# A change to a kernel

A Trainium2 kernel in Tile. Each change is traced through the code before it is run; then its result is given, and at the end why.

## The inputs

From the reference program:

~~~python
D_MODEL = 1024
BATCH = 1
SEQ = 512
DEPTH = 1
N_META = 16
SSM_WIDTH = D_MODEL // 2
SSM_GROUP = 16
SSM_GROUPS = SSM_WIDTH // SSM_GROUP
SSM_STATE = 64
MLSTM_WIDTH = D_MODEL // 2
MLSTM_HEADS = 4
MLSTM_HEAD_DIM = MLSTM_WIDTH // MLSTM_HEADS
MLSTM_CHUNK = 64
QK_CONV = 4
FFN_DIM = 2816
FFN_CONV = 3
NORM_EPS = 1e-6
PAD_LOG_INPUT_GATE = -1e4
IN_WIDTHS = (SSM_WIDTH, MLSTM_WIDTH, MLSTM_WIDTH, MLSTM_WIDTH, MLSTM_WIDTH, MLSTM_HEADS, MLSTM_HEADS, D_MODEL, D_MODEL)
IN_SPLITS = tuple(int(s) for s in np.cumsum(IN_WIDTHS)[:-1])
N_IN = int(sum(IN_WIDTHS))
HEAD_DIM = 64
N_HEADS = D_MODEL // HEAD_DIM
N_MOBA = N_HEADS // 4
N_FOX = (N_HEADS - N_MOBA) // 2
N_DIL = N_HEADS - N_MOBA - N_FOX
N_ALIBI = N_MOBA + N_DIL
MOBA_BLOCK = 256
MOBA_TOPK = 3
MOBA_QCHUNK = 32
FOX_QBLOCK = 128
DIL_PAIRS = ((128, 1), (512, 4), (2048, 16))
DIL_BLOCK = 128
D_FF = 4 * D_MODEL
QKV_COLS = 3 * D_MODEL
FOX_GATE_COLS = N_FOX * HEAD_DIM
W_MOBA = N_MOBA * HEAD_DIM
EPS = 1e-6
def setup_inputs(seed=0):
    out = dict(first_inputs(seed))
    for name, value in second_inputs(seed + 1).items():
        if name != "x":
            out[name + "_2"] = value
    return out
def setup_inputs(seed=0):
    import zlib
    import numpy as np
    out = dict(_drawn_inputs(seed))
    spreads = {}
    factors = {'g_mix_post': 3.292,
     'ssm_lambda_re': 8.0,
     'b_qk_conv': 4.444,
     'g_head_norm': 3.896,
     'g_ffn_pre': 3.214,
     'g_ffn_post': 4.757,
     'b_ffn_conv': 4.746,
     'attn_norm_2': 5.109,
     'b_forget_2': 3.489,
     'q_gain_2': 8.0,
     'k_gain_2': 8.0,
     'out_gain_2': 6.346,
     'mlp_norm_2': 4.356}
    for name, (base, spread) in spreads.items():
        noise = np.random.default_rng([zlib.crc32(name.encode()), seed]).standard_normal(out[name].shape)
        drawn = base * np.exp(spread * noise) if base else spread * noise
        out[name] = __import__('jax').numpy.asarray(drawn.astype(out[name].dtype))
    for name, factor in factors.items():
        out[name] = (out[name] * factor).astype(out[name].dtype)
    return out
~~~

## The kernel

This version passes the check below. Parts that the changes do not touch are left out, as marked.

~~~python
import math
from contextlib import ExitStack
import numpy as np
import concourse.bass as bass
import concourse.tile as tile
from concourse import mybir
from concourse._compat import with_exitstack
F = mybir.dt.float32
R = mybir.dt.float32r
I32 = mybir.dt.int32
AF = mybir.ActivationFunctionType
OP = mybir.AluOpType
PSUM = bass.MemoryType.PSUM
D = 1024
L = 528
S = 512
HF = 258
# ... lines 18 to 31 left out
def layout(i):
# ... lines 33 to 37 left out
    def cols(a):
# ... lines 39 to 82 left out
    o["wo1"] = tiles(i["w_out"][0])
# ... lines 84 to 100 left out
    mult = ((off <= 128).astype(int) + (off % 4 == 0) + (off % 16 == 0)) * (off >= 0)
# ... lines 102 to 108 left out
class Core:
    def __init__(self, tc, ctx, I, O, dbg=False):
        self.dbg = dbg
        self.wpx, self.wi = None, 0
        self.tc, self.nc, self.I, self.O, self.ctx = tc, tc.nc, I, O, ctx
        nc = tc.nc
        self.cp = ctx.enter_context(tc.tile_pool(name="const", bufs=1))
        self.wp = ctx.enter_context(tc.tile_pool(name="weights", bufs=2))
        self.xp = ctx.enter_context(tc.tile_pool(name="xn", bufs=1))
        self.sp = ctx.enter_context(tc.tile_pool(name="small", bufs=2))
        self.sp.tile([128, 8], F, name="pad", bufs=1)
        self.ones = self.cp.tile([128, 1], F, name="ones")
        nc.vector.memset(self.ones, 1.0)
        self.vec = self.cp.tile([128, NVEC], F, name="vec")
        nc.scalar.dma_start(self.vec, I["vec"])
        warm = self.cp.tile([128, 1], F, name="warm")
        nc.scalar.activation(warm, self.ones, AF.Square)
        self.idn = self.cp.tile([128, 128], F, name="idn")
        nc.gpsimd.memset(self.idn, 1.0)
        nc.gpsimd.affine_select(self.idn, self.idn, pattern=[[1, 128]], compare_op=OP.is_equal, fill=0.0,
                                base=0, channel_multiplier=-1)
        self.xh = self.xp.tile([128, 8, L], R, name="xh")
        self.xl = self.xp.tile([128, 8, L], R, name="xl")
        self.x2h, self.x2l = (x.rearrange("p k n -> p (k n)")[:, : 8 * S].rearrange("p (k n) -> p k n", n=S)
                              for x in (self.xh, self.xl))
    def v(self, name, c=0, n=1, p=128):
        b = VEC[name][0]
        return self.vec[:p, b + c : b + c + n]
    def split_w(self, src, n, eng=None, parts=None):
        nc = self.nc
        self.wi += 1
        wp = self.wpx if self.wpx is not None and self.wi % 2 else self.wp
        raw = self.wp.tile([128, 1024], F, name="wr", tag="wr", bufs=3)
        dst = raw[:, :n]
        nc.sync.dma_start(dst if len(src.shape) == 2 else dst.rearrange("p (m k) -> p m k", m=src.shape[1]), src)
        hi, lo = parts or (wp.tile([128, 1024], R, name=nm, tag=nm, bufs=2) for nm in ("wh", "wl"))
        nc.scalar.copy(hi[:, :n], raw[:, :n])
        (eng or nc.vector).tensor_sub(lo[:, :n], raw[:, :n], hi[:, :n].bitcast(F))
        return hi.rearrange("p (k m) -> p k m", m=128), lo.rearrange("p (k m) -> p k m", m=128)
    def mm3(self, outs, w, kt, xh, xl, first=True, last=True, order=None):
        hi, lo = w
        order = order or range(kt)
        for k in order:
            for t, (a, x) in enumerate(((hi, xh), (hi, xl), (lo, xh))):
                for p, o in enumerate(outs):
                    self.mm = self.nc.tensor.matmul(o, a[:, k, :], x(k, p), start=first and k == order[0] and t == 0,
                                                    stop=last and k == order[-1] and t == 2)
# ... lines 156 to 171 left out
    def tok_rstd(self, ps, acc, starts, scale=1.0 / D, spin=None):
        nc, n = self.nc, len(starts)
        for i, a in enumerate(acc):
            last = self.tok_sum(ps, a, starts, i == 0, i == len(acc) - 1)
            if spin is not None and spin[i]:
                self.spin(*spin[i], last)
        return self.tok_finish(ps, n, scale)
    def tok_sum(self, ps, a, starts, first, last):
        for j, s in enumerate(starts):
            ins = self.nc.tensor.matmul(ps[:, j : j + 1], a[:, s : s + 128], self.ones, start=first and j == 0,
                                        stop=last, skip_group_check=True)
        return ins
    def tok_finish(self, ps, n, scale=1.0 / D):
        nc = self.nc
        v = self.sp.tile([128, n], F, name="ms", tag=f"ms{n}")
        nc.vector.tensor_scalar(v, ps[:, :n], scale, EPS, op0=OP.mult, op1=OP.add)
        return self.rsqrt(v, n)
    def bcast_cols(self, cols, placed):
        for j, o in placed:
            ins = self.nc.tensor.transpose(o, cols[:, j : j + 1].to_broadcast([128, 128]), self.idn)
        return ins
    def spin(self, ps, n, after=None):
        with self.tc.issue_after(after.ins) if after is not None else ExitStack():
            for _ in range(n):
                self.nc.tensor.matmul(ps[:, :128], self.idn, self.idn, start=True, stop=True, skip_group_check=True)
    def exp_small(self, x, n):
# ... lines 198 to 203 left out
        nc.vector.tensor_scalar(k, xc, 1.4426950408889634, 12582912.0, op0=OP.mult, op1=OP.add)
        nc.vector.tensor_scalar_add(k, k, -12582912.0)
        r = t("ex_r")
        nc.vector.scalar_tensor_tensor(r, k, -0.693359375, xc, op0=OP.mult, op1=OP.add)
        nc.vector.scalar_tensor_tensor(r, k, 2.12194440e-4, r, op0=OP.mult, op1=OP.add)
        p = t("ex_p")
        nc.vector.tensor_scalar_mul(p, r, 1.0 / 5040)
        for c in (720, 120, 24, 6, 2, 1):
            nc.vector.scalar_tensor_tensor(p, p, 1.0 / c, r, op0=OP.add, op1=OP.mult)
        e = t("ex_e", I32)
        nc.vector.tensor_scalar(e, k, 127.0, 8388608.0, op0=OP.add, op1=OP.mult)
        o = t("ex_o")
        nc.vector.scalar_tensor_tensor(o, p, 1.0, e.bitcast(F), op0=OP.add, op1=OP.mult)
        return o
HEADTOK = (14, 270)
def mixer(c):
    nc, tc, I = c.nc, c.tc, c.I
    V, A, P = nc.vector, nc.scalar, nc.gpsimd
    xh, xl = c.xh, c.xl
    with ExitStack() as ctx:
# ... lines 224 to 226 left out
        for t, base in ((c.m4, 0), (c.mB, -112)):
            P.memset(t, 0.0)
            P.affine_select(t, t, pattern=[[1, 128]], compare_op=OP.is_ge, fill=NEG, base=base, channel_multiplier=-1)
        pd, pm = c.pd, c.pm
        def dense_ps():
            return pd.tile([128, 2, 512], F, name="d", tag="d")
        def misc():
            return pm.tile([128, 512], F, name="m", tag="m")
        hp = ctx.enter_context(tc.tile_pool(name="heads", bufs=1))
# ... lines 236 to 238 left out
        ssm = Ssm(c, hp, fs, misc, dr)
        with tc.tile_pool(name="xin", bufs=7, side="right") as xi:
            xts = []
            wgh = Mlstm.gate_weights(c, hp)
            for k in range(8):
                xt = xi.tile([128, L], F, name="xt")
                nc.sync.dma_start(xt, I["hT"][k])
                if k == 7:
                    w0 = c.split_w(I["w1"][0], 1024)
                xts.append(xt)
                A.activation(xh[:, k], xt, AF.Copy, scale=c.v("g_mix_pre", k))
                V.scalar_tensor_tensor(xl[:, k], xt, c.v("g_mix_pre", k), xh[:, k].bitcast(F),
                                       op0=OP.mult, op1=OP.subtract)
            parts = []
            for k in range(8):
                sq = xi.tile([128, L], F, name="sq", tag="sq" if k % 2 else f"acc{k}", bufs=2 if k % 2 else 1)
                A.activation(sq, xts[k], AF.Square)
                if k % 2:
                    V.tensor_add(parts[-1], parts[-1], sq)
                else:
                    parts.append(sq)
            cols = c.tok_rstd(misc(), parts, (0, 128, 256, 384, 400))
        rstd = mp.tile([128, L], F, name="rstd")
        rst2 = mp.tile([128, 2, HF], F, name="rst2")
        pa, pb = misc(), misc()
        c.bcast_cols(cols, [(0, pa[:, 0:128]), (1, pa[:, 128:256]), (2, pa[:, 256:384])])
        c.bcast_cols(cols, [(2, pb[:, 0:128]), (3, pb[:, 128:256]), (4, pb[:, 144:272])])
        A.copy(rstd[:, 0:256], pa[:, 0:256])
        A.copy(rstd[:, 256:528], pb[:, 0:272])
        A.copy(rst2[:, 0], pa[:, 14:272])
        A.copy(rst2[:, 1], pb[:, 14:272])
        rstd2v = rstd.rearrange("p (a b) -> p a b", a=2)
        def proj_full(idx, w=None):
            w = w or c.split_w(I["w1"][idx], 1024)
            ps = dense_ps()
            c.mm3([ps[:, 0, :264], ps[:, 1, :264]], w, 8,
                  lambda k, p: xh[:, k, 264 * p : 264 * p + 264], lambda k, p: xl[:, k, 264 * p : 264 * p + 264])
            return ps
        def proj_part(src, n=1024, a=None, b=None):
            w = c.split_w(src, n)
            ps = dense_ps()
            if a is None:
                fa = lambda k, p: xh[:, k, HEADTOK[p] : HEADTOK[p] + HF]
                fb = lambda k, p: xl[:, k, HEADTOK[p] : HEADTOK[p] + HF]
            else:
                fa, fb = (lambda k, p: a[:, k, p]), (lambda k, p: b[:, k, p])
            c.mm3([ps[:, 0, :HF], ps[:, 1, :HF]], w, n // 128, fa, fb)
            return ps
        fs2 = fctx.enter_context(tc.tile_pool(name="front2", bufs=1))
        ssm.fs2 = fs2
        ml = Mlstm(c, hp, misc, rstd, proj_full, proj_part, rst2)
# ... lines 290 to 292 left out
        coeffs, first, root = ssm.coeffs(), ml.proj(0), c.root
        for m in range(4):
            with tc.high_priority():
                w = c.split_w(I["w1"][m], 1024) if m else w0
# ... lines 297 to 306 left out
        for m in range(4):
            next(first, None)
# ... lines 309 to 315 left out
        first = ml.proj(1)
        ssm.kernel(0)
        ssm.kernel(1)
        ml.rows(fs2)
        for m in range(4):
            next(first, None)
# ... lines 322 to 330 left out
        for _ in first:
# ... lines 332 to 335 left out
        ybh = bp.tile([128, 4, 2, HF], R, name="ybh")
        ybl = bp.tile([128, 4, 2, HF], R, name="ybl")
        cctx = ctx.enter_context(ExitStack())
        ml.cp = cctx.enter_context(tc.tile_pool(name="core", bufs=1))
# ... lines 340 to 343 left out
        ya = hp.tile([128, 2, 4, 2, HF], R, name="ya", tag="A17")
        yah, yal = ya[:, 0], ya[:, 1]
        mgh = hp.tile([128, 8, 2, HF], R, name="mgh", tag="B18")
        mgl = [None] * 8
        def glu():
            yas = yield from ssm.back(yp)
            for m in range(4):
                for p in range(2):
                    t = yas[:, m, HEADTOK[p] : HEADTOK[p] + HF]
                    A.copy(yah[:, m, p], t)
                    V.tensor_sub(yal[:, m, p], t, yah[:, m, p].bitcast(F))
            yield
            for m in range(4):
                ps = proj_part(I["wglu"][m], 512, yah, yal)
                sg = yp.tile([128, 2, HF], F, name="sg", tag="sg", bufs=2)
                A.activation(sg, ps[:, :, :HF], AF.Sigmoid)
                for p, n in ((0, 256), (1, HF)):
                    t = yas[:, m, HEADTOK[p] : HEADTOK[p] + n]
                    V.tensor_mul(t, t, sg[:, p, :n])
                yield
            for m in range(4):
                for p in range(2):
                    t = yas[:, m, HEADTOK[p] : HEADTOK[p] + HF]
                    A.copy(yah[:, m, p], t)
                    V.tensor_sub(yal[:, m, p], t, yah[:, m, p].bitcast(F))
        def merge(m):
            sig = []
            for j in range(2):
                ps = proj_part(I["w1"][20 + 2 * m + j])
                own = m == 0 or m == 1 and j == 0
                sg = (gp if own else hp).tile([128, 2, HF], F, name=f"sg{j}", tag=f"sig{m}{j}" if own else "sig",
                                              bufs=1 if own else 7)
                V.tensor_mul(sg, ps[:, :, :HF], rst2)
                A.activation(sg, sg, AF.Sigmoid)
                sig.append(sg)
            yield
            for j, (a, b) in enumerate(((yah, yal), (ybh, ybl))):
                ps = proj_part(I["wab"][m, j], 512, a, b)
                V.tensor_mul(sig[j], ps[:, :, :HF], sig[j])
            P.tensor_add(sig[0], sig[0], sig[1])
            A.copy(mgh[:, m], sig[0])
            mgl[m] = hp.tile([128, 2, HF], R, name="mgl", tag="qkv", bufs=11)
            V.tensor_sub(mgl[m], sig[0], mgh[:, m].bitcast(F))
        side = glu()
        weave([ml.core(0, ybh, ybl), ml.proj(2)])
        weave([ml.core(1, ybh, ybl), ml.proj(3)])
        pipe = [merge(m) for m in range(8)]
        weave([ml.core(2, ybh, ybl)], side, pipe[:2], limit=3, skip=1)
        weave([ml.core(3, ybh, ybl)], side, pipe[2:4])
        for _ in side:
            pass
        for m in range(9):
            if 3 < m < 8:
                next(pipe[m])
            if m:
                for _ in pipe[m - 1]:
                    pass
        yctx.close()
        cctx.close()
        bctx.close()
        rp = c.ctx.enter_context(tc.tile_pool(name="resid", bufs=1, side="right"))
        c.x1 = y = rp.tile([128, 8, 2, HF], F, name="x1")
# ... lines 406 to 447 stand in the diff
    while live or once:
        for g in list(live):
            if next(g, live) is live:
                live.remove(g)
        skip -= 1
        if side is not None and limit > 0 and skip < 0:
            next(side, None)
            limit -= 1
        if once:
            next(once.pop(0))
class SumSq:
    def __init__(self, c, pool, n, count, eng=None, direct=1):
        self.c, self.pool, self.n, self.count, self.k, self.direct = c, pool, n, count, 0, direct
        self.eng = eng or c.nc.gpsimd
        self.parts = []
    def add(self, y, a=1):
        c = self.c
        if self.k == 0:
            sq = self.pool.tile([128, self.n], F, name="nacc", tag="nacc", bufs=1)
        elif self.direct > 1 and self.k >= self.count - self.direct:
            sq = self.pool.tile([128, self.n], F, name="ndir", tag="tab", bufs=3)
        else:
            sq = self.pool.tile([128, self.n], F, name="nsq", tag="nsq", bufs=2)
        c.nc.scalar.activation(sq if a == 1 else sq.rearrange("p (a b) -> p a b", a=a), y, AF.Square)
        if self.k == 0 or self.k >= self.count - self.direct:
            self.parts.append(sq)
        else:
            self.eng.tensor_add(self.parts[0], self.parts[0], sq)
        self.k += 1
class PostNorm(SumSq):
    def __init__(self, c, pool, n, count=8, eng=None, direct=1):
        super().__init__(c, pool, n, count, eng, direct)
    def finish(self, ps, outs, scale=1.0 / D, spins=(0, 0, 0), idle=None):
        c = self.c
        n = self.n
        starts = (0, 128, 256, 384) if n == 512 else (0, 128, 256, 384, 388)
        rs = outs() if callable(outs) else None
        first = outs[0] if rs is None else rs
        cols = c.tok_rstd(ps, self.parts, starts, scale, [(first, k) for k in spins[2 - len(self.parts) : 2]])
        if n == 512:
            last = c.bcast_cols(cols, [(j, first[:, 128 * j : 128 * j + 128]) for j in range(4)])
        else:
            c.bcast_cols(cols, [(0, first[:, 0:128]), (1, first[:, 128:256]), (2, first[:, 256:384])])
            last = c.bcast_cols(cols, [(j, outs[1][:, s - 256 : s - 128]) for j, s in ((2, 256), (3, 384), (4, 388))])
        if idle is not None:
            c.spin(idle, spins[2], last)
        return first
class PreNorm(SumSq):
    def __init__(self, c, pool, n, g, direct=1):
        super().__init__(c, pool, n, 8, direct=direct)
        self.g = g
    def part(self, k, x, a=slice(0, 2)):
        c, nc = self.c, self.c.nc
        if self.n == S:
            h, l = (t[:, k].rearrange("p (a b) -> p a b", a=2)[:, a] for t in (c.x2h, c.x2l))
        else:
            h, l = (t[:, k].rearrange("p (a b) -> p a b", a=2)[:, a, :HF] for t in (c.xh, c.xl))
        nc.scalar.activation(h, x[:, a], AF.Copy, scale=c.v(self.g, k))
        nc.vector.scalar_tensor_tensor(l, x[:, a], c.v(self.g, k), h.bitcast(F), op0=OP.mult, op1=OP.subtract)
    def split(self, k, x):
        self.part(k, x)
        self.add(x, 2)
    def finish(self, ps, starts):
        return self.c.tok_rstd(ps, self.parts, starts)
class Ssm:
    def __init__(self, c, pool, front, misc, dram):
        self.c, self.ss, self.misc, self.dr = c, front, misc, dram
        self.hp = pool
        ss = front
        self.rb = ss.tile([128, 2, G, GH], F, name="ssm_b", tag="t4", bufs=2)
        self.rc = ss.tile([128, 2, G, GH], F, name="ssm_c")
        self.CA = pool.tile([128, G, 9, GH], F, name="CA", tag="B18")
        self.X = pool.tile([128, 2, G, NCH], F, name="X", tag="A17")
        self.Yi = pool.tile([128, G, NCH], F, name="Yi")
        self.AR = pool.tile([128, 2, 2, G], F, name="AR")
        self.U, self.ws, self.tm = {}, {}, {}
    def pads(self):
        ss, dram = self.ss, self.dr
        z = ss.tile([GH, 8, 112], F, name="z", tag="t4", bufs=2)
        self.c.nc.vector.memset(z, 0.0)
        self.kd = []
        for i in range(4):
            kd = dram.tile([GH, 8, 240], F, name="kd", tag=f"kd{i}", bufs=1)
            self.c.nc.scalar.dma_start(kd[:, :, :112], z)
            self.kd.append(kd)
    def load(self):
        nc, I = self.c.nc, self.c.I
        nc.sync.dma_start(self.rb.rearrange("p a g h -> p a (g h)"), I["ssm"][:, 0:2])
        nc.sync.dma_start(self.rc.rearrange("p a g h -> p a (g h)"), I["ssm"][:, 2:4])
    def t32(self, nm, n=G, dt=F):
        return self.ss.tile([128, n], dt, name=nm, tag=f"sm{n}", bufs=13)
    def coeffs(self):
        c, nc, ss = self.c, self.c.nc, self.ss
        V, A = nc.vector, nc.scalar
# ... lines 542 to 550 left out
        V.tensor_scalar(k, th, 1.0 / (2 * math.pi), 12582912.0, op0=OP.mult, op1=OP.add)
# ... lines 552 to 555 left out
        V.scalar_tensor_tensor(r, k, -c1, th, op0=OP.mult, op1=OP.add)
        V.scalar_tensor_tensor(r, k, -c2, r, op0=OP.mult, op1=OP.add)
        V.scalar_tensor_tensor(r, k, -c3, r, op0=OP.mult, op1=OP.add)
# ... lines 559 to 571 left out
        for lo, n in ((1, 1), (2, 2), (4, 4)):
            br = pr[:, lo : lo + 1].to_broadcast([128, n, G]) if n > 1 else pr[:, lo : lo + 1]
            bi = pi[:, lo : lo + 1].to_broadcast([128, n, G]) if n > 1 else pi[:, lo : lo + 1]
            xr, xi = pr[:, 1 : 1 + n], pi[:, 1 : 1 + n]
            yr, yi = pr[:, lo + 1 : lo + 1 + n], pi[:, lo + 1 : lo + 1 + n]
            m1 = ss.tile([128, 4, G], F, name="m1", tag="cm", bufs=2)
            V.tensor_mul(yr, xr, br)
# ... lines 579 to 581 left out
            V.tensor_mul(yi, xr, bi)
# ... lines 583 to 622 left out
    def powers(self):
        V = self.c.nc.vector
        t = self.fs2.tile([128, 2, 9, G], F, name="cpow", tag="ws", bufs=2)
# ... lines 626 to 628 left out
    def table(self, eng, out, tmp, x1, x2, p1, p2, gs, e0, ne):
# ... lines 630 to 633 left out
        def pb(p):
            return p[:, e0 : e0 + ne, gs : gs + n].rearrange("p e g -> p g e").unsqueeze(3).to_broadcast(shp)
        eng.tensor_tensor(tmp, xb(x2), pb(p2), op=OP.mult)
        eng.tensor_tensor(out, xb(x1), pb(p1), op=OP.mult)
        eng.tensor_tensor(out, out, tmp, op=OP.add)
    def load_u(self, m, u):
        nc = self.c.nc
        U = self.U[m] = self.hp.tile([128, 8, NCH], F, name="U", tag="qkv", bufs=11)
# ... lines 642 to 644 left out
    def prep(self, m):
        c, nc, ss, misc = self.c, self.c.nc, self.ss, self.misc
        V, A = nc.vector, nc.scalar
# ... lines 648 to 651 left out
        ws = self.fs2.tile([128, 8, 128], F, name="ws", tag="ws", bufs=2)
        for q in range(2):
            ps = misc()
# ... lines 655 to 657 left out
            A.copy(ws[:, 4 * q : 4 * q + 4].rearrange("p g m -> p (g m)"), ps)
        self.ws[m] = ws
    def inputs(self, m):
        c, nc, misc = self.c, self.c.nc, self.misc
        A = nc.scalar
        gs, U, ws = 8 * m, self.U[m], self.ws[m]
        for q in range(2):
            ps = misc()
            for j in range(4):
                nc.tensor.matmul(ps[:, NCH * j : NCH * j + NCH], ws[:, 4 * q + j], U[:, 4 * q + j],
                                 start=True, stop=True)
            g0 = gs + 4 * q
            A.copy(self.X[:, 0, g0 : g0 + 4].rearrange("p g c -> p (g c)"), ps[:, : 4 * NCH])
# ... lines 671 to 676 left out
    def kernel(self, m):
        c, nc, ss, misc = self.c, self.c.nc, self.ss, self.misc
        V, A, P = nc.vector, nc.scalar, nc.gpsimd
        gs = 8 * m
        U = self.U[m]
# ... lines 682 to 684 left out
        for q in range(2):
            ps = misc()
# ... lines 687 to 689 left out
            A.copy(kt[:, 4 * q : 4 * q + 4].rearrange("p g x -> p (g x)"), ps[:GH])
# ... lines 691 to 699 left out
    def intra(self, m):
        nc, misc, A = self.c.nc, self.misc, self.c.nc.scalar
        gs, U, tm = 8 * m, self.U[m], self.tm.pop(m)
        for q in range(2):
            ps = misc()
# ... lines 705 to 707 left out
            A.copy(self.Yi[:, gs + 4 * q : gs + 4 * q + 4].rearrange("p g c -> p (g c)"), ps[:, : 4 * NCH])
    def recur(self):
        P, X = self.c.nc.gpsimd, self.X
        for k in range(1, NCH - 1):
            a = self.hp.tile([128, 2, 2, G], F, name="ra", tag="ra", bufs=2)
            b = self.hp.tile([128, 2, G], F, name="rb", tag="rb", bufs=2)
            P.tensor_tensor(a, self.AR, X[:, :, :, k - 1].unsqueeze(1).to_broadcast([128, 2, 2, G]), op=OP.mult)
            P.tensor_tensor(b, a[:, 0], a[:, 1, ::-1], op=OP.add)
            P.tensor_tensor(X[:, :, :, k], X[:, :, :, k], b, op=OP.add)
    def back(self, yp):
        c, nc, misc = self.c, self.c.nc, self.misc
        V, A = nc.vector, nc.scalar
# ... lines 720 to 740 left out
class Mlstm:
# ... lines 742 to 744 left out
    def __init__(self, c, pool, misc, rstd, proj_full, proj_part, rst2):
        self.c, self.hd, self.misc, self.rstd, self.rst2 = c, pool, misc, rstd, rst2
        self.proj_full, self.proj_part = proj_full, proj_part
        self.ready = {}
    @staticmethod
    def gate_weights(c, hd):
        nc = c.nc
        V, A = nc.vector, nc.scalar
        raw = hd.tile([128, 8, 8], F, name="wgr")
        nc.scalar.dma_start(raw.rearrange("p k m -> p (k m)"), c.I["wg"])
        hi = c.wp.tile([128, 8, 128], R, name="wgh", tag="wh", bufs=2)
        V.memset(hi.bitcast(F), 0.0)
        for d, s in ((0, 4), (32, 0)):
            A.copy(hi[:, :, d : d + 4], raw[:, :, s : s + 4])
            V.tensor_sub(hi[:, :, 64 + d : 68 + d], raw[:, :, s : s + 4], hi[:, :, d : d + 4].bitcast(F))
        return hi
    def gates(self):
        c, nc, hd, misc = self.c, self.c.nc, self.hd, self.misc
        V, A, P = nc.vector, nc.scalar, nc.gpsimd
        hi = self.wgh
        pg = misc(), misc()
        for k in range(8):
            for x in (c.xh, c.xl):
                for p in range(2):
                    nc.tensor.matmul(pg[p][:, :264], hi[:, k], x[:, k, 264 * p : 264 * p + 264],
                                     start=k == 0 and x is c.xh, stop=k == 7 and x is c.xl)
        self.f = f = hd.tile([4, L], F, name="f", tag="qkv", bufs=11)
        self.li = li = hd.tile([4, L], F, name="li", tag="qkv", bufs=11)
        for r, d in ((f, 0), (li, 32)):
            for p in range(2):
                rv = r[:, 264 * p : 264 * p + 264]
                A.copy(rv, pg[p][64 + d : 68 + d, :264])
                with c.tc.issue_after(c.root.ins):
                    V.tensor_add(rv, rv, pg[p][d : d + 4, :264])
    def rows(self, fs2):
        c, nc, hd, misc = self.c, self.c.nc, self.hd, self.misc
        V, A, P = nc.vector, nc.scalar, nc.gpsimd
        def row(nm):
            return hd.tile([4, L], F, name=nm, tag="h2", bufs=3)
        f, li = (fs2.tile([4, L], F, name=nm, tag="sa", bufs=2) for nm in ("f2", "li2"))
        V.tensor_mul(f, self.f, self.rstd[0:4])
        V.tensor_mul(li, self.li, self.rstd[0:4])
        V.tensor_scalar_add(f, f, c.v("bg_f", 0, 1, 4))
        V.tensor_scalar_add(li, li, c.v("bg_i", 0, 1, 4))
        lf = c_log_sigmoid(c, row, f, L)
        B = hd.tile([4, L], F, name="B", tag="qkv", bufs=11)
        V.tensor_tensor_scan(B, lf, lf, 0.0, op0=OP.add, op1=OP.bypass)
        V.tensor_sub(li, li, B)
        cm = hd.tile([4, L], F, name="cm")
        V.tensor_tensor_scan(cm, li, li, 0.0, op0=OP.max, op1=OP.max)
        V.tensor_add(B, B, cm)
        V.tensor_scalar_mul(cm, cm, -1.0)
        self.nM = cm
        ps = misc()
        for i in range(5):
            s = self.SS[i]
            n = min(128, L - s)
            nc.tensor.transpose(ps[:n, 4 * i : 4 * i + 4], li[:, s : s + n], c.idn[:4, :4])
            t = self.TS[i]
            nc.tensor.transpose(ps[:, 32 + 4 * i : 36 + 4 * i], B[:, t : t + 128], c.idn[:4, :4])
        self.Ac = hd.tile([128, 5, 4], F, name="Ac")
        acf = self.Ac.rearrange("p i h -> p (i h)")
        A.copy(acf[:, :16], ps[:, :16])
        A.copy(acf[:16, 16:20], ps[:16, 16:20])
        self.em = hd.tile([128, 5, 4], F, name="em")
        A.activation(self.em.rearrange("p i h -> p (i h)"), ps[:, 32:52], AF.Exp, scale=-1.0)
# ... lines 811 to 815 left out
    def conv(self, ps, ch, out):
        c, nc, hd = self.c, self.c.nc, self.hd
        V, A, P = nc.vector, nc.scalar, nc.gpsimd
# ... lines 819 to 824 left out
        for i in (2, 1, 0):
            V.scalar_tensor_tensor(y, cv[:, i : i + L], c.v("w_qk", 4 * ch + i), y, op0=OP.mult, op1=OP.add)
        A.activation(out, y, AF.Silu)
    def proj(self, h):
        c, nc, hd = self.c, self.c.nc, self.hd
        V, A = nc.vector, nc.scalar
# ... lines 831 to 836 left out
        ps = self.proj_full(6 + 4 * h)
# ... lines 838 to 841 left out
        ps = self.proj_part(c.I["w1"][7 + 4 * h])
        sg = hd.tile([128, 2, HF], F, name="so", tag="sig", bufs=7)
        self.last = V.tensor_mul(sg, ps[:, :, :HF], self.rst2)
        A.activation(sg, sg, AF.Sigmoid)
        self.ready[h] = (q, k, v, sg)
    def core(self, h, ybh, ybl):
        c, nc, hd, cp, misc = self.c, self.c.nc, self.hd, self.cp, self.misc
        V, A = nc.vector, nc.scalar
        q, k, v, sg = self.ready[h]
        Vt = self.Vt
        pa, pb = misc(), misc()
        for i in range(4):
            nc.tensor.transpose(pa[:, 128 * i : 128 * i + 128], v[:, 128 * i : 128 * i + 128], c.idn)
        nc.tensor.transpose(pb[:16, :128], v[:, 512:528], c.idn)
        A.copy(Vt[:, 0:4, 0:128], pa.rearrange("p (i m) -> p i m", m=128))
        A.copy(Vt[:16, 4, 0:128], pb[:16, :128])
# ... lines 858 to 860 left out
        pa, pb = misc(), misc()
        nc.tensor.matmul(pa, row, self.nM[:, :512], start=True, stop=True)
        nc.tensor.matmul(pb[:, :128], row, self.nM[:, 400:528], start=True, stop=True)
        A.copy(nb[:, :512], pa)
        A.copy(nb[:, 512:], pb[:, 112:128])
        V.tensor_add(nm[:, :512].rearrange("p (a b) -> p a b", a=4), pa.rearrange("p (a b) -> p a b", a=4),
                     self.m4.unsqueeze(1).to_broadcast([128, 4, 128]))
        V.tensor_add(nm[:16, 512:], pb[:16, :128], self.mB)
# ... lines 869 to 871 left out
        for i in range(5):
# ... lines 873 to 879 left out
            for a, b in (((0, 264), (264, 528)) if i == 0 else ((0, w),)):
                ps = misc()
# ... lines 882 to 887 left out
        na, nb2 = misc(), misc()
# ... lines 889 to 903 left out
        r = hd.tile([128, 5], F, name="rr", tag="c5", bufs=8)
# ... lines 905 to 910 left out
        V.tensor_scalar(w2, w2, 1.0 / 128, EPS, op0=OP.mult, op1=OP.add)
# ... lines 912 to 917 left out
        pa, pb = misc(), misc()
        for o, j in ((pa[:, 0:128], 0), (pa[:, 128:256], 1), (pa[:, 256:384], 2), (pb[:, 0:128], 2),
                     (pb[:, 128:256], 3), (pb[:, 144:272], 4)):
            nc.tensor.transpose(o, hb[:, j], c.idn)
        for p, t in enumerate((pa, pb)):
            V.scalar_tensor_tensor(sg[:, p], t[:, 14:272], c.v("g_head", h), sg[:, p], op0=OP.mult, op1=OP.mult)
        A.copy(ybh[:, h], sg)
        V.tensor_sub(ybl[:, h], sg, ybh[:, h].bitcast(F))
def c_log_sigmoid(c, row, f, n):
    V, A = c.nc.vector, c.nc.scalar
    e, w = row("ls_e"), row("ls_w")
    V.scalar_tensor_tensor(e, f, -1.0, f, op0=OP.mult, op1=OP.min)
    A.activation(e, e, AF.Exp)
    V.tensor_scalar_add(w, e, 1.0)
    V.scalar_tensor_tensor(e, w, -1.0, e, op0=OP.add, op1=OP.subtract)
    A.activation(w, w, AF.Ln)
    V.tensor_sub(w, w, e)
    V.scalar_tensor_tensor(e, f, 0.0, w, op0=OP.min, op1=OP.subtract)
    return e
def res(c, m):
    return c.x1[:, m, :, 2:HF]
def res_update(c, pool, m, y, g, rs, pre):
    V, P = c.nc.vector, c.nc.gpsimd
    t = pool.tile([128, S], F, name="ru", tag="ru", bufs=2)
    tv, x = t.rearrange("p (a b) -> p a b", a=2), res(c, m)
    if m == 0:
        for a in range(2):
            s = slice(256 * a, 256 * a + 256)
            V.scalar_tensor_tensor(t[:, s], y[:, s], c.v(g, m), rs[:, s], op0=OP.mult, op1=OP.mult)
            V.tensor_add(x[:, a], x[:, a], tv[:, a])
            pre.part(m, x, slice(a, a + 1))
        pre.add(x, 2)
        return
# ... lines 951 to 956 stand in the diff
    def inner(x):
        return lambda k, p: x[:, k].rearrange("p (a b) -> p a b", a=2)[:, :, 2:HF]
    w = c.split_w(c.I["wgu"][f, 0], 1024)
    g = c.pd.tile([128, 2, 512], F, name="fg", tag="d")
    c.mm3([g[:, 0, :HF], g[:, 1, :HF]], w, 8, half(c.xh), half(c.xl))
    w = c.split_w(c.I["wgu"][f, 1], 1024)
    u = c.pm.tile([128, 512], F, name="fm", tag="m")
    c.mm3([u.rearrange("p (a b) -> p a b", a=2)], w, 8, inner(c.xh), inner(c.xl))
    return g, u
def ffn(c, rr):
    nc, tc, I = c.nc, c.tc, c.I
    V, A, P = nc.vector, nc.scalar, nc.gpsimd
    xh, xl = c.xh, c.xl
    with ExitStack() as ctx:
        fp = ctx.enter_context(tc.tile_pool(name="ffn", bufs=2))
        pd, pm = c.pd, c.pm
        ah = fp.tile([128, 11, S], R, name="ah", bufs=1)
        al = fp.tile([128, 11, S], R, name="al", bufs=1)
        y = fp.tile([128, 8, S], F, name="fy", bufs=1)
        post = PostNorm(c, fp, S)
        for ch in range(2):
            for j in range(11):
                f = 11 * ch + j
                if f == 2:
                    with c.tc.issue_after(c.root.ins):
                        ps, up = ffn_products(c, f)
                else:
                    ps, up = c.first[f] if f < 2 else ffn_products(c, f)
                gs = fp.tile([128, 2, HF], F, name="gs")
                V.tensor_mul(gs, ps[:, :, :HF], rr)
                a = fp.tile([128, 2, 256], F, name="ga")
                A.activation(a, gs[:, :, 2:HF], AF.Identity, scale=c.v("w_fc", 3 * f + 2), bias=c.v("b_fc", f))
                for i in (1, 0):
                    V.scalar_tensor_tensor(a, gs[:, :, i : i + 256], c.v("w_fc", 3 * f + i), a,
                                           op0=OP.mult, op1=OP.add)
                A.activation(a, a, AF.Gelu_apprx_tanh)
                t = fp.tile([128, 2, 256], F, name="gt")
                V.tensor_mul(t, up.rearrange("p (a b) -> p a b", a=2), rr[:, :, 2:])
                P.tensor_mul(t, t, a)
                tf = t.rearrange("p a b -> p (a b)")
                A.copy(ah[:, j], tf)
                V.tensor_sub(al[:, j], tf, ah[:, j].bitcast(F))
            for m in range(8):
                ps = pm.tile([128, 512], F, name="fm", tag="m")
                for k0, kn in ((0, 8), (8, 3)):
                    w = c.split_w(I["wd1"][ch, m][:, 128 * k0 : 128 * (k0 + kn)], 128 * kn)
                    c.mm3([ps], w, kn, lambda k, p: ah[:, k0 + k], lambda k, p: al[:, k0 + k],
                          first=k0 == 0, last=k0 == 8)
                if ch == 0:
                    A.copy(y[:, m], ps)
                else:
                    V.tensor_add(y[:, m], y[:, m], ps)
                    post.add(y[:, m])
        rs = pm.tile([128, 512], F, name="fm", tag="m")
        post.finish(pm.tile([128, 512], F, name="fm", tag="m"), [rs], spins=(4, 8, 10),
                    idle=pm.tile([128, 512], F, name="fm", tag="m"))
        pre = PreNorm(c, fp, S, "attn_norm", 0)
        for m in range(8):
            res_update(c, fp, m, y[:, m], "g_ffn_post", rs, pre)
        cols = pre.finish(pm.tile([128, 512], F, name="fm", tag="m"), (0, 128, 256, 384))
        keep_rstd(c, cols, pm.tile([128, 512], F, name="fm", tag="m"))
def keep_rstd(c, cols, ps):
    V, A = c.nc.vector, c.nc.scalar
    c.rcol = c.cp.tile([128, 4], F, name="rcol")
    c.rcol2 = c.cp.tile([128, 4], F, name="rcol2")
    V.tensor_copy(c.rcol, cols)
    V.tensor_mul(c.rcol2, cols, cols)
    c.rrow = c.xp.tile([128, S], F, name="rrow", tag="rrow")
    c.bcast_cols(cols, [(j, ps[:, 128 * j : 128 * j + 128]) for j in range(4)])
    A.copy(c.rrow, ps)
def attn(c):
    nc, tc, I = c.nc, c.tc, c.I
    V, A, P = nc.vector, nc.scalar, nc.gpsimd
    xh, xl = c.x2h, c.x2l
    with ExitStack() as ctx:
        ap = ctx.enter_context(tc.tile_pool(name="attn", bufs=2))
        pd = c.pd
        po_ = c.po
        pm = ctx.enter_context(tc.tile_pool(name="apm", bufs=2, space=PSUM))
        def dense():
            return pd.tile([128, 512], F, name="ad", tag="ad")
        def scores():
            return pm.tile([128, 512], F, name="as", tag="as", bufs=2)
        def turned():
            return pm.tile([128, 512], F, name="at", tag="at", bufs=2)
# ... lines 1042 to 1047 left out
        P.memset(maskb, 0.0)
        P.affine_select(maskb, maskb, pattern=[[-1, 128]], compare_op=OP.is_ge, fill=NEG, base=0,
# ... lines 1050 to 1053 left out
        def tokproj(src, pss):
            for kk in range(2):
                hi, lo = (x.rearrange("p k m -> p (k m)").rearrange("p (k m) -> p k m", m=256)
                          for x in c.split_w(src[:, 1024 * kk : 1024 * kk + 1024], 1024, None))
                for k4 in range(4):
                    k = 4 * kk + k4
                    for tt in range(4):
                        o = pss[tt // 2][:, 256 * (tt % 2) : 256 * (tt % 2) + 256]
                        for i, (x, w) in enumerate(((xh, hi), (xl, hi), (xh, lo))):
# ... lines 1063 to 1068 left out
        def values(ch):
            pss = [dense(), dense()]
            yield from tokproj(I["wqkv"][ch, 2], pss)
# ... lines 1072 to 1079 left out
        def qk(ch, s):
            pss = [dense(), dense()]
            yield from tokproj(I["wqkv"][ch, s], pss)
            ms = c.sp.tile([128, 16], F, name="qms", tag="qms")
            o = ap.tile([128, 4, 256], F, name="qn", tag="qn", bufs=3)
            for b in range(2):
                A.copy(o[:, 2 * b : 2 * b + 2].rearrange("p a b -> p (a b)"), pss[b])
                sq = ap.tile([128, S], F, name="sq", tag="nsq", bufs=2).rearrange("p (a b) -> p a b", b=64)
                ov = o[:, 2 * b : 2 * b + 2].rearrange("p t (h d) -> p (t h) d", d=64)
                A.activation(sq.rearrange("p a b -> p (a b)"), pss[b], AF.Square)
                V.tensor_reduce(ms[:, 8 * b : 8 * b + 8], sq, axis=mybir.AxisListType.X, op=OP.add)
# ... lines 1091 to 1093 left out
            V.tensor_scalar(w, w, 1.0 / 64, EPS, op0=OP.mult, op1=OP.add)
# ... lines 1095 to 1097 left out
            for b in range(2):
                ov = o[:, 2 * b : 2 * b + 2].rearrange("p t (h d) -> p (t h) d", d=64)
                P.tensor_mul(ov, ov, ms[:, 8 * b : 8 * b + 8].unsqueeze(2).to_broadcast([128, 8, 64]))
# ... lines 1101 to 1103 left out
        def stacks(pair):
# ... lines 1105 to 1110 left out
            for e in range(2):
                me, ot = (slice(0, 64), slice(64, 128)) if e == 0 else (slice(64, 128), slice(0, 64))
# ... lines 1113 to 1128 left out
        def softmax(h):
# ... lines 1130 to 1134 left out
            else:
                nc.sync.dma_start(tab, I["tab"][h if h < 4 else h - 6])
# ... lines 1137 to 1139 left out
            for tiles_ in ((3,), (0, 2), (1,)):
                ps, e = scores(), 0
                for i in tiles_:
# ... lines 1143 to 1151 left out
                    V.tensor_tensor_reduce(out=p[:, off[i] : off[i] + n], in0=ps[:, b:e], in1=t, scale=1.0,
                                           scalar=-3e38, op0=OP.add, op1=OP.max, accum_out=mx[:, i : i + 1])
# ... lines 1154 to 1159 left out
            for i in range(4):
                pi = p[:, off[i] : off[i] + 128 * (i + 1)]
                P.tensor_scalar(pi, pi, den[:, i : i + 1], 1.0, op0=OP.mult, op1=OP.mult)
            prob[h] = p
            yield
        def mix(h):
# ... lines 1166 to 1169 left out
            for tiles_ in ((0,), (1, 3), (2,)):
                pt, e = turned(), 0
                for j in tiles_:
                    for i in range(j, 4):
                        nc.tensor.transpose(pt[:, e : e + 128], p[:, off[i] + 128 * j : off[i] + 128 * j + 128], c.idn)
                        e += 128
                ph = ap.tile([128, S], R, name="ph", tag="ph", bufs=2)
                first = tiles_ == (0,)
                pl = ap.tile([128, S], R, name="pl", tag="pl0" if first else "pl", bufs=1 if first else 2)
                A.copy(ph[:, :e], pt[:, :e])
                V.tensor_sub(pl[:, :e], pt[:, :e], ph[:, :e].bitcast(F))
# ... lines 1181 to 1201 left out
        def parts(b, n):
# ... lines 1203 to 1206 left out
        norms, rows = {}, {}
# ... lines 1208 to 1222 left out
        def row(b):
            rs = norms.pop(b).finish(turned(), turned, 1.0 / (128 * group(b)[1]), (6 if b == 2 else 0, 0, 0))
            rows[b] = (c.xp.tile([128, S], F, name="orow", tag="rrow") if b == 2 else
# ... lines 1226 to 1236 left out
        def out_parts(b, count, step):
            for m in range(8):
                if m % count == 0:
                    ws = out_weights(m, count, b)
# ... lines 1241 to 1245 left out
        def slices(ps, w, kt, a, b, step, order=None):
# ... lines 1247 to 1332 left out
        for _ in fill:
            pass
        pre = PreNorm(c, ap, S, "mlp_norm", 0)
# ... lines 1336 to 1342 left out
        ws = []
# ... lines 1344 to 1355 left out
        c.first = [up_product(c, j, pss[j], early[j] if j < len(early) else None) for j in range(4)]
        with tc.high_priority():
            cols = pre.finish(turned(), (0, 128, 256, 384))
            keep_rstd(c, cols, turned())
def up_product(c, j, ps, parts=None):
# ... lines 1361 to 1363 left out
def mlp(c):
    nc, tc, I = c.nc, c.tc, c.I
    V, A, P = nc.vector, nc.scalar, nc.gpsimd
    xh, xl = c.xh, c.xl
    with ExitStack() as ctx:
        fp = ctx.enter_context(tc.tile_pool(name="mlp", bufs=3))
        c.wpx, c.wi = ctx.enter_context(tc.tile_pool(name="mweights", bufs=2)), 0
        pm = ctx.enter_context(tc.tile_pool(name="mpd", bufs=4, space=PSUM))
        count = iter(range(1000))
# ... lines 1373 to 1378 left out
        for ch in range(2):
# ... lines 1380 to 1390 left out
            for m in range(8):
                ps = dense()
                pieces = ((0, 512),) if ch == 0 or m < 7 else ((0, 256), (256, 512))
                ws = []
# ... lines 1395 to 1409 left out
def build(ctx, tc, I, O, dbg=False, stages=3):
    c = Core(tc, ctx, I, O, dbg)
    with ExitStack() as c.fctx:
        c.pd = c.fctx.enter_context(tc.tile_pool(name="pd", bufs=2, space=PSUM))
        c.pm = c.fctx.enter_context(tc.tile_pool(name="pm", bufs=4, space=PSUM))
        rr = mixer(c)
# ... lines 1416 to 1421 left out
    with tc.tile_pool(name="apd", bufs=3, space=PSUM) as c.pd, tc.tile_pool(name="apo", bufs=1, space=PSUM) as c.po:
        attn(c)
        mlp(c)
def kernel(**inputs):
# ... lines 1426 to 1429 left out
    I = {k: nc.dram_tensor(f"in_{k}_dram", v.shape, F, kind="ExternalInput").ap() for k, v in arrays.items()}
    O = {"out": nc.dram_tensor("out_0_dram", OUT_SHAPE, F, kind="ExternalOutput").ap()}
# ... lines 1432 to 1436 left out
~~~

## The check

Each version is built for the chip and then run in the instruction-level simulator with its race detector on. The run must end, and the outputs must be finite and agree with the reference within bounds. A version can fail by a data race, a semaphore race, a deadlock, NaN or inf, wrong values, a read of memory that it has not written, or a refusal by the build. The simulator fills memory that was never written with NaN and refuses most reads of bytes that still belong to an earlier tile. Tile gives a tile its slot at its first write; tiles of one tag take their slots in the order in which the code first writes them, while other ready work may be reordered; a deadlock over slots is found when the kernel is built. The race detector takes semaphore waits and drains, with what follows from them, as order. Queue order serves between TensorE's matmuls and transposes, except in the row-tile case below; on another engine it does not order a compute instruction's write after an earlier compute instruction's read, whatever the distance. It also counts as data races, when nothing orders them, two engines on one PSUM bank and 32-partition quadrant, reads included; two matmuls from different row tiles of one tiling mode into one bank and quadrant; and two Pool instructions in which different Q7 cores both read or both write the same 16 partitions, the cores being counted from each operand's start partition. A wait on an engine's compute instruction covers its earlier compute instructions. Most reads of SBUF or PSUM bytes last written under another tensor's name are refused, padding included.

## Change 1, to the kernel above

~~~diff
--- before.py
+++ after.py
@@ -406,42 +406,51 @@
         rp.tile([128, 72], F, name="rpad")
         c.wpx = c.fctx.enter_context(tc.tile_pool(name="fweights", bufs=2, side="right"))
         op = ctx.enter_context(tc.tile_pool(name="merge", bufs=2))
-        post = PostNorm(c, op, 2 * HF)
+        rr = c.xp.tile([128, 2, HF], F, name="ffn_rstd", tag="rrow")
+        pre = [PreNorm(c, op, HF, "g_ffn_pre", 0) for p in range(2)]
+        thirds = (0, 128, HF - 128)
+        def spread(cols):
+            ps = misc()
+            c.bcast_cols(cols, [(j, ps[:, s : s + 128]) for j, s in enumerate(thirds)])
+            return ps[:, :HF]
+        def project(p, post, m):
+            w = c.split_w(I["wo1"][m], 1024)
+            ps = dense_ps()[:, 0, :HF]
+            c.mm3([ps], w, 8, lambda k, _: mgh[:, k, p], lambda k, _: mgl[k][:, p])
+            A.copy(y[:, m, p], ps)
+            post.add(y[:, m, p])
+        def residual(p, rs, m):
+            xr = op.tile([128, HF], F, name="xr", tag="xr", bufs=4)
+            nc.sync.dma_start(xr, I["hT"][m][:, HEADTOK[p] : HEADTOK[p] + HF])
+            t = op.tile([128, HF], F, name="pt", tag="pt", bufs=2)
+            V.scalar_tensor_tensor(t, y[:, m, p], c.v("g_mix_post", m), rs, op0=OP.mult, op1=OP.mult)
+            V.tensor_add(y[:, m, p], t, xr)
+            pre[p].part(m, y[:, m], slice(p, p + 1))
+            pre[p].add(y[:, m, p])
+        def rows(p):
+            with tc.high_priority():
+                A.copy(rr[:, p], spread(pre[p].finish(misc(), thirds)))
+        post = [PostNorm(c, op, HF) for p in range(2)]
         for m in range(8):
-            w = c.split_w(I["wo1"][m], 1024)
-            ps = dense_ps()
-            c.mm3([ps[:, 0, :HF], ps[:, 1, :HF]], w, 8, lambda k, p: mgh[:, k, p], lambda k, p: mgl[k][:, p])
-            A.copy(y[:, m], ps[:, :, :HF])
-            post.add(y[:, m].rearrange("p a b -> p (a b)"))
-        pa, pb = misc(), misc()
-        post.finish(misc(), [pa, pb], spins=(4, 8, 6), idle=misc())
-        pre = PreNorm(c, op, 2 * HF, "g_ffn_pre", 0)
-        for m in range(8):
-            xr = op.tile([128, 2, HF], F, name="xr", tag="xr", bufs=4)
-            for p in range(2):
-                nc.sync.dma_start(xr[:, p], I["hT"][m][:, HEADTOK[p] : HEADTOK[p] + HF])
-            t = op.tile([128, 2, HF], F, name="pt", tag="pt", bufs=2)
-            for p, ps in enumerate((pa, pb)):
-                V.scalar_tensor_tensor(t[:, p], y[:, m, p], c.v("g_mix_post", m), ps[:, 2 * p : 2 * p + HF],
-                                       op0=OP.mult, op1=OP.mult)
-                if m == 0:
-                    V.tensor_add(y[:, m, p], t[:, p], xr[:, p])
-                    pre.part(m, y[:, m], slice(p, p + 1))
-            if m == 0:
-                pre.add(y[:, m], 2)
-            else:
-                (P if m % 2 else V).tensor_add(y[:, m], t, xr)
-                pre.split(m, y[:, m])
-        c.first = [ffn_products(c, f) for f in range(2)]
-        with tc.high_priority():
-            ffn_rstd = pre.finish(misc(), (0, 128, 256, 384, 388))
-            rr = c.xp.tile([128, 2, HF], F, name="ffn_rstd", tag="rrow")
-            pa, pb = misc(), misc()
-            c.bcast_cols(ffn_rstd, [(0, pa[:, 0:128]), (1, pa[:, 128:256]), (2, pa[:, 256:384])])
-            c.bcast_cols(ffn_rstd, [(2, pb[:, 0:128]), (3, pb[:, 128:256]), (4, pb[:, 132:260])])
-            rf = rr.rearrange("p a b -> p (a b)")
-            A.copy(rf[:, 0:256], pa[:, 0:256])
-            A.copy(rf[:, 256:516], pb[:, 0:260])
+            project(0, post[0], m)
+        project(1, post[1], 0)
+        rs = spread(c.tok_rstd(misc(), post[0].parts, thirds))
+        for m in range(1, 8):
+            project(1, post[1], m)
+            residual(0, rs, m - 1)
+        residual(0, rs, 7)
+        rs = spread(c.tok_rstd(misc(), post[1].parts, thirds))
+        rows(0)
+        ws = [[c.split_w(I["wgu"][f, j], 1024) for j in range(2)] for f in range(2)]
+        c.first = [(c.pd.tile([128, 2, 512], F, name="fg", tag="d"), c.pm.tile([128, 512], F, name="fm", tag="m"))
+                   for f in range(2)]
+        for p in range(2):
+            if p:
+                for m in range(8):
+                    residual(1, rs, m)
+            for f in range(2):
+                ffn_half(c, ws[f], c.first[f], p)
+        rows(1)
     return rr
 def weave(gens, side=None, once=(), limit=99, skip=0):
     live, once = list(gens), list(once)
@@ -951,6 +960,11 @@
     V.scalar_tensor_tensor(t, y, c.v(g, m), rs, op0=OP.mult, op1=OP.mult)
     P.tensor_add(x, x, tv)
     pre.split(m, x)
+def ffn_half(c, ws, outs, p):
+    def moving(x, b):
+        return lambda k, _: x[:, k, 264 * p + b : 264 * p + HF]
+    c.mm3([outs[0][:, p, :HF]], ws[0], 8, moving(c.xh, 0), moving(c.xl, 0))
+    c.mm3([outs[1][:, 256 * p : 256 * p + 256]], ws[1], 8, moving(c.xh, 2), moving(c.xl, 2))
 def ffn_products(c, f):
     def half(x):
         return lambda k, p: x[:, k, 264 * p : 264 * p + HF]
~~~

### Trace

1. The diff, in order.
- Mixer tail: one `PostNorm` over 516 columns becomes `post[0]`, `post[1]` over HF = 258. One `PreNorm` becomes `pre[0]`, `pre[1]`. All four draw from pool `op`.
- `rr` ("ffn_rstd", tag "rrow") is created earlier. `thirds` = (0, 128, 130).
- `spread` is one `misc()` bank with three transposes.
- `project(p, post, m)` is one `split_w`, one `dense_ps()` tile (only bank 0 used), `mm3`, `A.copy` and `post.add`.
- `residual(p, rs, m)` uses "xr" (bufs=4), "pt" (bufs=2), `pre[p].part` and `pre[p].add`.
- `rows(p)` finishes a `PreNorm` into `rr[:, p]`.
- Driver: eight `project(0)`, one `project(1)`, then `project(1)` and `residual(0)` interleaved. After that come `rows(0)`, four weight splits held at once, and `ffn_half` on each half around `residual(1)`.
- New function `ffn_half`.

2. Shapes of `ffn_half`. `moving(x, 0)` reads columns 264p to 264p+258 into `outs[0][:, p, :HF]`, 258 wide. `moving(x, 2)` reads 264p+2 to 264p+258, 256 wide, into `outs[1][:, 256p : 256p+256]`. The old `half` and `inner` read the same columns. `ffn` reads `up.rearrange("p (a b) -> p a b", a=2)`, so half p sits at 256p. The layouts agree.

3. Do both halves of `outs[1]` in one bank spoil each other? The p=1 group's `start` clears the bits of the whole 2 KiB bank. The Trainium skill's PSUM page says that bits are cleared and data is not. The p=0 group has had its last matmul by then in TensorE program order, and nothing accumulates on columns 0..255 afterwards. The data stays intact.

4. Do the four held weight pairs fit? `split_w` picks `wpx` when `self.wi % 2`, otherwise `wp`, with "wh"/"wl" at bufs=2 in each. Four consecutive calls put two pairs in each pool, and no further `split_w` occurs before `ffn_half(..., 1)`. The raw tiles ("wr", bufs=3) are free after the copy and subtraction. Room is sufficient.

5. PSUM tag "m", 4 slots. Late order of first writes: the sum and spread for `rs`, the sum and spread of `rows(0)`, u0, u1, then the two of `rows(1)`. While `residual(1)` runs, `rs`, u0 and u1 are live, which is three. The two `rows(0)` banks are released by work that needs neither u tile. `rows(1)` needs two slots: one is free, and the other comes from `rs` once `residual(1)` is through. Tag "d" has two slots, taken by the two "fg" tiles after the projections. No cycle exists here by itself.

6. `spread` with `thirds`: transposes go to columns 0..127, 128..255 and 130..257. The third overwrites 130..255 with the values of tokens 130..257, which are the same tokens. All 258 columns are written. `tok_sum` reads `a[:, 130:258]`, inside a 258-wide tile.

7. SBUF tags in `op`. `SumSq.add` writes:
`if self.k == 0: sq = self.pool.tile(..., name="nacc", tag="nacc", bufs=1)`
and otherwise, with `direct` at 0 or 1, `tag="nsq", bufs=2`. All four objects pass `op`, so they share one nacc slot and two nsq slots. Previously `post.finish` stood before the first `pre.add` in the code, so only one accumulator was live. Is that still so?

8. First handover. `post[0]` writes nacc in `project(0, post[0], 0)`. Its k=7 square is also kept in `parts`, since 7 >= 8 - 1. `project(1, post[1], 0)` then asks for nacc while `post[0].parts` is still to be read by `tok_rstd`. Those sum matmuls depend only on `post[0]`'s own work and a free "m" bank, and other ready work may move ahead of the waiting Square. The slot is then released, so this handover completes although the code order looks wrong.

9. Second handover. `post[1]`'s nacc is last read by `c.tok_rstd(misc(), post[1].parts, thirds)`, placed after `residual(0, rs, 7)`. It needs all eight `project(1)` calls, since `parts` ends with the k=7 square. In the m=1 trip, `residual(0, rs, 0)` calls `pre[0].add` with k=0, asking for nacc. That Square waits until `post[1]` has been summed. Does `post[1]` still get there without `pre[0]`?

10. Hand run of nsq (2 slots), in the order of first writes:
- m=1: `post[1]` k=1 takes a slot, is added into `post[1]`'s nacc by Pool, and is released. `pre[0]` k=0 waits for nacc.
- m=2: `post[1]` k=2 takes a slot and is released after its add. `pre[0]` k=1 (`residual(0, rs, 1)`) takes an nsq slot. Its release needs `self.eng.tensor_add(self.parts[0], self.parts[0], sq)`, where `parts[0]` is `pre[0]`'s nacc, which has no slot and is unwritten. The nsq slot stays held.
- m=3: `post[1]` k=3 takes the other slot and releases it. `pre[0]` k=2 takes it and holds it for the same reason.
- m=4: `post[1]` k=4 needs an nsq slot. Both belong to `pre[0]`.

11. The cycle: `post[1]` k=4 waits for an nsq slot. Those slots wait for Pool adds into `pre[0]`'s nacc. That nacc waits for the single slot held by `post[1]`'s nacc. That slot waits for the `tok_rstd` matmuls on `post[1].parts`, and the part kept at k=7 is first written after k=4 on the same tag. Could reordering escape? Tiles of one tag are first written in code order, so k=4 of `post[1]` cannot pass k=1 and k=2 of `pre[0]`. `tc.high_priority` covers only `rows`, and a priority changes neither slots nor data dependences.

12. Does anything else free the slots? `pre[0]` has `direct=0`, so every k from 1 to 7 goes through the add. The "tab" branch requires `direct > 1`. `op` is one pool, and no object gets its own tag. Nothing printed breaks the cycle.

13. Remaining places. `project` writes `y[:, m, p]` before `residual` reads it. `residual` loads all 258 columns of `xr`. `part` with `slice(p, p + 1)` writes the half of `xh`/`xl` that `ffn_half` reads. `c.root` is assigned in lines left out, so its use in `ffn` cannot be traced further. No earlier fault shows.

14. Weighing. The operands, shapes and PSUM use hold up, while the shared nacc and nsq slots form a closed wait on every schedule, reached at the m=4 trip. Slots are assigned when the kernel is built, so the expectation is that the build reports the deadlock before any simulation.

Verdict before the run: it deadlocks (chance of passing: 4 in 100).

### Result

The version deadlocked.

~~~text
DeadlockException: Deadlock detected!
Tile nacc_4876 (needed by I-4877, InstActivation from kernel.py::480) is waiting for a slot of tag 'nacc' (without tag= or offset=, a tile's tag is its name) of pool 'merge' (bufs=1); all of that tag's slots are held by nacc_4804.
Tile nsq_5000 (needed by I-5001, InstActivation from kernel.py::480) is waiting for a slot of tag 'nsq' (without tag= or offset=, a tile's tag is its name) of pool 'merge' (bufs=2); all of that tag's slots are held by nsq_4920, nsq_4965.
Tile xr_5374 (needed by I-5375, InstDMACopy from kernel.py::424) is waiting for a slot of tag 'xr' (without tag= or offset=, a tile's tag is its name) of pool 'merge' (bufs=4); all of that tag's slots are held by xr_5335, xr_5344, xr_5354, xr_5364.
Tile wh_5572 (needed by I-5574, InstTensorCopy from kernel.py::145) is waiting for a slot of tag 'wh' (without tag= or offset=, a tile's tag is its name) of pool 'fweights' (bufs=2); all of that tag's slots are held by wh_5213, wh_5225.
Tile wr_5723 (needed by I-5724, InstDMACopy from kernel.py::143) is waiting for a slot of tag 'wr' (without tag= or offset=, a tile's tag is its name) of pool 'weights' (bufs=3); all of that tag's slots are held by wr_5570, wr_5625, wr_5668.
Tile wh_5627 (needed by I-5629, InstTensorCopy from kernel.py::145) is waiting for a slot of tag 'wh' (without tag= or offset=, a tile's tag is its name) of pool 'weights' (bufs=2); all of that tag's slots are held by wh_5219, wh_5231.
If the tiles on a line above must be live at the same time, raise bufs= for their tag or give some of them another tag.
  line 1446, in kernel: with tile.TileContext(nc, schedule_with_timeline_sim=True) as tc:
~~~

## Trying a fix

Steps 9 to 11 found this. `nacc_4876` is `pre[0]`'s accumulator, kept out by `post[1]`'s `nacc_4804`; `nsq_5000` is `post[1]`'s k=4 square, kept out by `pre[0]`'s `nsq_4920` and `nsq_4965`. A second "nacc" slot is needed for the 258-column objects.

~~~diff
--- before.py
+++ after.py
@@ -473,5 +473,5 @@
         c = self.c
         if self.k == 0:
-            sq = self.pool.tile([128, self.n], F, name="nacc", tag="nacc", bufs=1)
+            sq = self.pool.tile([128, self.n], F, name="nacc", tag="nacc", bufs=2 if self.n == HF else 1)
         elif self.direct > 1 and self.k >= self.count - self.direct:
             sq = self.pool.tile([128, self.n], F, name="ndir", tag="tab", bufs=3)
~~~

`pre[0]` can take the slot that `post[0]` leaves after its sum, while `post[1]` keeps the other; `pre[1]` follows once `post[1]` is summed. The "nsq" squares then drain through Pool. Two 258-column accumulators hold as many bytes as the old 516-column one. The waits on "xr", "wh" and "wr" look like followers. The chief risk is a second fault in left-out code, such as `c.root` or the scratch of `rsqrt` at three columns. Chance of passing: 83 in 100.

The patched version passed the check.

The run confirms that a second "nacc" slot opens the wait, that no deadlock stood behind it, and that the left-out `c.root` and `rsqrt` lines feared in the forecast do no harm in the simulator; the patched version was not run on a chip. The patch cures the fault and gives up no part of the change. It adds no order: `pre[0]` already needs `post[0]`'s sum through `rs`, and `pre[1]` needs `post[1]`'s.

## Why change 1 failed

The deciding rule is stated with the check: tiles of one tag are first written in the order in which the code writes them, so `post[1]`'s later squares cannot pass those of `pre[0]`. Before the change the same single "nacc" slot was enough, because `post.finish(...)` stood before the first `pre.add` and `pre.split`. The first sum was complete before the second accumulator asked for the slot.

On a chip. The build stops while the instructions are being ordered, so no program exists and nothing reaches a chip.

The trace in hindsight. Steps 9 to 11 decided it and hold: they place the closing of the circle at the k=4 square of the m=4 trip. The message shows one held "nacc", two held "nsq" and a third "nsq" waiting. Step 8's handover from `post[0]` to `post[1]` also fits: `nacc_4804` and `nacc_4876` are 72 numbers apart, too few for the eight `project` calls of 24 matmuls each that lie between the first squares of `post[0]` and `post[1]`, so the waiting accumulator is `pre[0]`'s. The passing run bears out steps 2 to 6 as far as the check reaches, the "m" and "d" slot counts of step 5 among them. Step 13 left `c.root` open because its assignment is not printed; the patched version passed with it untouched.

To carry over. When two running sums that once followed each other are interleaved, check whether their accumulators share a tag with too few slots for the sums that are live together, and whether the later sum's waiting temporaries can fill the slots that the earlier sum needs in order to finish.
